# Trunk of S5/conv block, sparse attention block and routed expert layers

A Trainium2 kernel in Tile, and a series of changes to it. Each change is traced through the code, then its result is given.

The residual `h` stays in SBUF as two row tiles of 1024 columns, and each block adds its result to it in place. `even` projects with split float32r matmuls, interleaves the S5 generator `steps` with a gated convolution, and `odd` runs attention units fed by `quantum` and queued generator jobs; both finish through `Dense`. `moe` routes the rows, gathers them by one-hot matmuls with `Pm`, runs expert pairs from weight slabs in the ten-slot `ring`, and scatters back into `h`, with `overflow` behind a runtime `If`. `pe` accumulates in eight PSUM banks tagged `acc`, `mm`, `tp` and `o`, while `ac` and `ve` evacuate and compute, `po` computes in SBUF and `sy` loads. The code is written under `tc.manual_schedule()`, and Tile supplies the semaphores and passes a slot on only after the earlier tile's accesses.

## The inputs

The reference program's inputs, by name, type and shape:

~~~text
x: float32 [1, 256, 1024]
ev_norm_mix: float32 [1, 1024]
ev_w_in: float32 [1, 1024, 2560]
ev_w_out: float32 [1, 1024, 1024]
s5_lam_re: float32 [1, 16, 64]
s5_lam_im: float32 [1, 16, 64]
s5_log_dt: float32 [1, 16]
s5_b_re: float32 [1, 16, 64, 16]
s5_b_im: float32 [1, 16, 64, 16]
s5_c_re: float32 [1, 16, 16, 64]
s5_c_im: float32 [1, 16, 16, 64]
s5_d: float32 [1, 256]
s5_w_glu: float32 [1, 256, 256]
conv_w: float32 [1, 3, 768]
conv_b: float32 [1, 768]
od_norm_mix: float32 [1, 1024]
od_w_in: float32 [1, 1024, 2340]
od_w_out: float32 [1, 1024, 1024]
moba_q_norm: float32 [1, 64]
moba_k_norm: float32 [1, 64]
nsa_q_norm: float32 [1, 64]
nsa_kcmp_norm: float32 [1, 64]
nsa_ksel_norm: float32 [1, 64]
nsa_kwin_norm: float32 [1, 64]
cmp_pe_k: float32 [1, 32, 64]
cmp_w1_k: float32 [1, 2048, 256]
cmp_w2_k: float32 [1, 256, 64]
cmp_pe_v: float32 [1, 32, 64]
cmp_w1_v: float32 [1, 2048, 256]
cmp_w2_v: float32 [1, 256, 64]
moe_norm: float32 [2, 1024]
moe_w_group: float32 [2, 1024, 4]
moe_b_group: float32 [2, 4]
moe_w_expert: float32 [2, 1024, 16]
moe_b_expert: float32 [2, 16]
moe_w_gate: float32 [2, 16, 1024, 256]
moe_w_up: float32 [2, 16, 1024, 256]
moe_w_down: float32 [2, 16, 256, 1024]
~~~

## The kernel

This version passes the check below. Parts that the changes do not touch are left out, as marked.

~~~python
import math
from contextlib import ExitStack
import concourse.bass as bass
import concourse.tile as tile
from concourse import mybir
from concourse._compat import with_exitstack
F32 = mybir.dt.float32
F32R = mybir.dt.float32r
BF = mybir.dt.bfloat16
I32 = mybir.dt.int32
AF = mybir.ActivationFunctionType
OP = mybir.AluOpType
AX = mybir.AxisListType
EPS = 1e-6
RND = 12582912.0
LOG2E = 1.4426950408889634
LN2H, LN2L = 0.693359375, -2.12194440e-4
EXPC = (1 / 720, 1 / 120, 1 / 24, 1 / 6, 0.5, 1.0, 1.0)
NEG = -1e30
P = 128
_CST = {}
_SML = {}
_S5 = {}
def _table(d, items):
    o = 0
    for n, w in items:
        d[n] = (o, w)
        o += w
    return o
NCST = _table(_CST, [("tri", 128), ("iota", 64), ("cmask", 128), ("m01", 32), ("blk", 128), ("rep", 192), ("bm", 6),
                     ("least", 16), ("sel", 20)])
NSM0 = 8 * 3 + 12 + 32 + 128
NSML = _table(_SML, [("ldt", 8), ("lr", 8), ("li", 8), ("trig", 12), ("gcol", 32), ("ident", 128),
                     ("d", 2), ("cw", 18), ("cb", 6), ("gain", 6),
                     ("rb", 40), ("wr", 320), ("pe", 32), ("w2", 256)])
NS5 = _table(_S5, [("b", 256), ("c", 256), ("glu", 512)])
EV_SPLIT = 'vvvvvvvvvvvvvvvvvvvv'
EV_STEPS = '0000000001111111111221111000'
EV_CONV = 'vvvvvv'
OD_SPLIT = 'vvvvvvvvvvvvvvppvvpppvvppppppppppppp'
OD_ORDER = 'T0 S3 C1 M3 E2 Q V-1 D'
EV_OUT_POOL = ()
OD_OUT_POOL = (1, 3, 5, 9, 11, 13)
OD_WAIT = {1: 3, 3: 3, 4: 2, 5: 3, 6: 1, 7: 3}
FIX = 6
OD_SLABS = [(0, 512), (512, 292), (804, 512), (1316, 512), (1828, 512)]
@with_exitstack
def tile_trunk(ctx: ExitStack, tc: tile.TileContext, x, cst, sml, s5c, ev_w_in, ev_w_out, od_w_in, od_w_out,
# ... lines 49 to 51 left out
    cpool = ctx.enter_context(tc.tile_pool(name="consts", bufs=1))
    ring = ctx.enter_context(tc.tile_pool(name="ring", bufs=10))
    big = ctx.enter_context(tc.tile_pool(name="big", bufs=1))
    psum = ctx.enter_context(tc.tile_pool(name="psum", bufs=2, space=bass.MemoryType.PSUM))
    def ps(tag, shape, dt=F32):
        return psum.tile(shape, dt, name=tag, tag=tag, bufs={"acc": 3, "mm": 2, "tp": 2, "o": 1}[tag])
    ctx.enter_context(tc.manual_schedule())
    h = big.tile([P, 2, 1024], F32, name="h")
    S = cpool.tile([P, NSML], F32, name="sml")
    C = cpool.tile([P, NCST], F32, name="cst")
    sy.dma_start(S[:, :NSM0], sml[:, :NSM0])
    def load_x(f):
        v = slice(f * 512, (f + 1) * 512)
        sy.dma_start(h[:, :, v], x[:, v].rearrange("(t p) n -> p t n", p=P))
    load_x(0)
    def cs(n):
        o, w = _CST[n]
        return C[:, o:o + w]
    def sm(n):
        o, w = _SML[n]
        return S[:, o:o + w]
    ident = sm("ident")
    zero = cpool.tile([P, P], BF, name="zero")
    ve.memset(zero, 0.0)
    spare = cpool.tile([P, 1], F32, name="spare")
    ve.memset(spare, 1.0)
    gcol = sm("gcol").rearrange("p (i c) -> p i c", i=4)
    def slab():
        return ring.tile([P, 2048], F32, name="slab")
# ... lines 81 to 108 left out
    def expert(w, l, e):
        return w[l, e] if isinstance(e, int) else w[l, bass.ds(e, 1)].rearrange("o a b -> (o a) b")
    def load_expert(l, e, s=None):
        return [load_half(l, e, m, slab() if s is None else s[m]) for m in range(2)]
# ... lines 113 to 124 left out
    MAGIC = float(0x5F3759DF)
    half = [slice(0, 64), slice(64, 128)]
    def rsq2(pool, y, v, shape, eng=None):
        e = eng or ve
        t = [pool.tile(list(shape), F32, name=f"rsq{i}_{len(shape)}_{shape[-1]}", bufs=2) for i in range(2)]
        e.tensor_scalar(y.bitcast(I32), v.bitcast(I32), -0.5, MAGIC, op0=OP.mult, op1=OP.add)
        e.tensor_scalar(t[0], v, -0.5, None, op0=OP.mult)
        for _ in range(3):
            e.tensor_tensor(t[1], y, y, op=OP.mult)
            e.tensor_tensor(t[1], t[1], t[0], op=OP.mult)
            if eng:
                e.tensor_scalar(t[1], t[1], 1.5, None, op0=OP.add)
                e.tensor_tensor(y, t[1], y, op=OP.mult)
            else:
                e.scalar_tensor_tensor(y, t[1], 1.5, y, op0=OP.add, op1=OP.mult)
    def sumsq(ss, t):
        junk = big.tile([P, 1024], BF, name="junk")
        ac.activation(junk, h[:, t], AF.Square, accum_out=ss[:, t:t + 1])
    def rstd(ss, eng=None):
        rs = big.tile([P, 2], F32, name="rs", bufs=2)
# ... lines 145 to 147 left out
    def root_rstd(ss, rs):
        e = [big.tile([P, 2], F32, name=f"rt{i}", bufs=2) for i in range(2)]
        ve.scalar_tensor_tensor(ss[:, 0], ss[:, 1], 1.0 / 1024, ss[:, 0], op0=OP.mult, op1=OP.add)
        ac.activation(e[0], ss[:, 0], AF.Sqrt)
        yield
        ve.reciprocal(rs, e[0])
        ve.tensor_tensor(e[1], rs, rs, op=OP.mult)
        ve.scalar_tensor_tensor(e[1], e[1], -0.5, ss[:, 0], op0=OP.mult, op1=OP.mult)
        ve.scalar_tensor_tensor(rs, e[1], 1.5, rs, op0=OP.add, op1=OP.mult)
    def new_ss():
        return big.tile([P, 2], F32, name="ss", bufs=2)
    def split(hi, lo, src, eng=None):
        ac.activation(hi, src, AF.Copy)
        (eng or ve).tensor_tensor(lo, src, hi.bitcast(F32), op=OP.subtract)
    def copy(i, o, s):
        if i % 2:
            ac.activation(o, s, AF.Copy)
        else:
            ve.tensor_copy(o, s)
    def col(v, c):
        return v[:, c * P:(c + 1) * P]
    def h_T(i):
        xh = big.tile([P, 8, 256], F32R, name="xh")
        xl = big.tile([P, 8, 256], F32R, name="xl")
# ... lines 172 to 193 left out
    def late_consts():
        nonlocal identb, trib, cmaskb, onesb, wr
        identb = cpool.tile([P, P], BF, name="identb")
        po.tensor_copy(identb, ident)
        trib = cpool.tile([P, P], BF, name="trib")
        po.tensor_copy(trib, cs("tri"))
        cmaskb = cpool.tile([P, P], BF, name="cmaskb")
        po.tensor_copy(cmaskb, cs("cmask"))
        onesb = cpool.tile([P, P], BF, name="onesb")
# ... lines 203 to 209 left out
    def even():
        with tc.tile_pool(name="even", bufs=1, reuse_waits="tile") as sp:
            order = [("u", 0), ("u", 1)] + [(k, j) for j in range(6) for k in ("xc", "gc", "gb")]
            W, slabs = {}, {}
            def weights(i):
                if i < 20:
                    wh = sp.tile([P, 8, P], F32R, name="w", bufs=6)
                    wl = sp.tile([P, 8, P], F32R, name="w", bufs=6)
                    W[i] = [wh, wl]
                    if i:
                        parts(i, 0, 8)
# ... lines 221 to 237 left out
            xh, xl, more = h_T(0)
            def mm(i, c0, c1):
                if c0 == 0:
                    W[i].append(ps("mm" if i > 1 else "acc", [P, 256]))
# ... lines 242 to 260 left out
            rB = sp.tile([P, 2, 256], F32, name="rB")
            yh = big.tile([P, 8, 256], F32R, name="yh")
            yl = big.tile([P, 8, 256], F32R, name="yl")
            uT = sp.tile([P, 2, 256], F32, name="uT")
            z = sp.tile([P, 258], F32, name="z")
            ve.memset(z[:, 0:2], 0.0)
            st = {}
            tt = ve.tensor_tensor
            steps = s5.steps(yh, yl)
            at = {i: int(EV_STEPS[i]) for i in range(20)}
            dense = None
            for i, (k, j) in enumerate(order):
# ... lines 273 to 275 left out
                if k == "u":
                    st[j] = p
                    if j:
                        pr = ps("tp", [P, 256])
                        for t in range(2):
                            pe.transpose(pr[:, t * P:(t + 1) * P], rs[:, t:t + 1].to_broadcast([P, P]), ident)
                        ac.activation(rB[:, 0], pr, AF.Copy)
                        ac.activation(rB[:, 1], pr, AF.Square)
                        for t in range(2):
                            tt(uT[:, t], st[t], rB[:, 0], op=OP.mult)
                        s5.shuffle(uT)
                        slabs[4] = load_ev(4)
                        wo = load_out(ev_w_out)
                elif k == "xc":
                    st["xc"] = sp.tile([P, 256], F32, name="xc")
                    tt(st["xc"], p, rB[:, 1], op=OP.mult)
                elif k == "gc":
                    tt(z[:, 2:], p, st["xc"], op=OP.mult)
                    cv = sp.tile([P, 256], F32, name="cv")
                    cw, cb = sm("cw").rearrange("p (k j) -> p k j", k=3), sm("cb")
                    ac.activation(cv, z[:, 0:256], AF.Identity, scale=cw[:, 0, j:j + 1], bias=cb[:, j:j + 1])
                    ve.scalar_tensor_tensor(cv, z[:, 1:257], cw[:, 1, j:j + 1], cv, op0=OP.mult, op1=OP.add)
                    ve.scalar_tensor_tensor(cv, z[:, 2:258], cw[:, 2, j:j + 1], cv, op0=OP.mult, op1=OP.add)
                    (po if EV_CONV[j] == 'p' else ve).tensor_tensor(cv, cv, rB[:, 0], op=OP.mult)
                    st["cv"] = cv
                else:
                    y = sp.tile([P, 256], F32, name="yb", tag="xc")
                    tt(y, p, st["cv"], op=OP.mult)
                    split(yh[:, 2 + j], yl[:, 2 + j], y)
                if i == 17:
                    dense = Dense(lambda: sp.tile([P, 1024], F32R, name="w", bufs=6), 1024,
                                  [((2 + i) % 8, wo[i], 0) for i in range(8)], yh, yl, EV_OUT_POOL)
                if i > 17:
                    dense.weights(2)
                for _ in range(at.get(i, 0)):
                    next(steps)
            go = lambda n: [next(steps) for _ in range(n)]
            bank = {(t, f): ps("o" if t * f else "acc", [P, 512]) for t in range(2) for f in range(2)}
            hooks = {i: (lambda i=i: go(int(EV_STEPS[20 + i]))) for i in range(8)}
            dense.run(0, 8, bank, 2, hooks, 2, 2, router_in)
    class Dense:
        def __init__(s, alloc, n, units, yh, yl, pool):
            s.alloc, s.n, s.units, s.yh, s.yl, s.pool, s.W, s.done = alloc, n, units, yh, yl, pool, {}, 0
        def weights(s, k):
            while s.done < min(k, len(s.units)):
                _, v, o = s.units[s.done]
                wh, wl = s.alloc(), s.alloc()
                ac.activation(wh, v[:, o:o + s.n], AF.Copy)
                (po if s.done in s.pool else ve).tensor_tensor(wl, v[:, o:o + s.n], wh.bitcast(F32), op=OP.subtract)
                s.W[s.done] = wh, wl
                s.done += 1
        def mm(s, i, t, acc, first, last, fs=None):
            c = s.units[i][0]
            wh, wl = s.W[i]
            for m, (a, b) in enumerate(((s.yh, wh), (s.yl, wh), (s.yh, wl))):
                for f in fs or range(s.n // 512):
                    pe.matmul(acc[t, f], a[:, c, t * P:(t + 1) * P], b[:, f * 512:(f + 1) * 512],
                              start=(first and m == 0), stop=(last and m == 2))
        def run(s, i0, i1, acc, ahead, hooks, tail, n_last, last):
            for i in range(i0, i1 - tail):
                s.weights(i + ahead)
                if i in hooks:
                    hooks[i]()
                for t in range(2):
                    s.mm(i, t, acc, i == i0, i == i1 - 1)
            s.weights(i1)
            ac.activation(spare, spare, AF.Sqrt)
            fs = range(s.n // 512)
            for t, bank in [(0, fs)] + [(1, [f]) for f in fs]:
                for i in range(i1 - tail, i1):
                    if t and bank[0] == fs[-1] and i == i1 - n_last:
                        last()
                    s.mm(i, t, acc, i == i0, i == i1 - 1, bank)
                for f in bank:
                    s.add(t, f, acc)
        def add(s, t, f, acc):
            o = s.units[-1][2] if s.n == 512 else f * 512
            v = h[:, t, o:o + 512]
            ve.tensor_tensor(v, v, acc[t, f], op=OP.add)
            if not t or o < 512:
                half_sum(t, o // 512)
            if not t and o:
                x_in["xh"] = big.tile([P, 2, 8, P], F32R, name="xhm", tag="xh")
                first_part(0)
    class S5:
        def __init__(s, sp):
            s.sp = sp
        def first(s):
            sp = s.sp
            s.T = T = lambda n, shape=(P, 8), dt=F32: sp.tile(list(shape), dt, name=n)
# ... lines 366 to 370 left out
            for i in range(4):
# ... lines 372 to 376 left out
                quarter.append(c)
            for i, (c0, c1) in enumerate(zip((LOG2E, LN2H, LN2L, 0.0, 0.0), [2.0 / math.pi] + quarter)):
                ve.memset(s.rc[:, i, 0:1], c0)
                ve.memset(s.rc[:, i, 1:2], c1)
            ve.memset(s.one[:, 0:1], -1.0)
            ve.memset(s.one[:, 1:2], 0.0)
            s.Bk = T("s5Bk", (P, 8, 4, 32))
            s.Z = [T(f"s5Z{i}", (P, 2, 8, 32)) for i in range(2)]
            s.mt = T("s5mt", (P, 8, 64))
            s.Cb = T("s5Cb", (P, 2, 8, 32))
            po.memset(s.Cb, 0.0)
            po.memset(s.Bk, 0.0)
            for v in s.Z:
                po.memset(v, 0.0)
            po.memset(s.mt, 0.0)
            s.dt = T("s5dt")
            r, n, bits, o = T("s5r0"), T("s5n0"), T("s5b0", dt=I32), s.dt
            ts, stt = ve.tensor_scalar, ve.scalar_tensor_tensor
            ve.tensor_copy(s.co[:, 2:, 1:3], sm("trig").rearrange("p (k i) -> p k i", i=2))
# ... lines 396 to 412 left out
        def load(s):
            s.cw = s.sp.tile([P, NS5], F32, name="s5c")
            sy.dma_start(s.cw, s5c)
            s.glu = s.cw[:, _S5["glu"][0]:][:, :_S5["glu"][1]]
        def prep(s):
            T = s.T
# ... lines 419 to 426 left out
            W = T("s5W", (P, 4, 8))
# ... lines 428 to 487 left out
            w12 = s.sp.tile([P, 2, 4, 8, 16], F32, name="s5w", tag="s5X")
# ... lines 489 to 501 left out
            E = T("s5E", (P, 2, 8, 64))
# ... lines 503 to 530 left out
            yield
            s.Oc = Oc = s.sp.tile([P, 4, 2, 8, 16], F32, name="s5Oc", tag="s5Bc")
            for r, (i, j) in enumerate(((s.cc[:, 0], s.nci), (s.nci, s.cc[:, 0]))):
                tt(w1, vk(4, i), ak(4, 0), op=OP.mult)
                tt(w2, vk(4, j), ak(4, 1), op=OP.mult)
                tt(Oc[:, :, r], w1, w2, op=OP.subtract if r else OP.add)
        def shuffle(s, uT):
            sp = s.sp
            s.uT = uT
            uS = sp.tile([P, 2, 4, 64], F32, name="uS")
            ve.tensor_copy(uS, uT.rearrange("p i (c s) -> p i s c", s=4))
            s.u4 = u4 = sp.tile([P, 9, 64], F32, name="u4")
            ve.memset(u4[:, 8], 0.0)
            for k in range(4):
                for m in range(4):
                    sy.dma_start(u4[32 * k:32 * k + 32, m:8:4], uS[32 * m:32 * m + 32, :, 3 - k])
        def spread(s, v, i):
            Z = s.Z[i % 2]
            for q in range(2):
                sl, o = slice(64 * q, 64 * q + 64), slice(16 * q, 16 * q + 16)
                copy(1, Z[sl, :, :, o].rearrange("p r a h -> p (r a) h"), v[sl].rearrange("p r a h -> p (r a) h"))
            return Z
        def steps(s, yh, yl):
# ... lines 554 to 567 left out
            for r in range(2):
                for a0 in (0, 4):
                    p = ps("tp", [P, 4, P])
                    for a in range(4):
                        pe.transpose(p[:, a], s.Bk[:, a0 + a].rearrange("p k h -> p (k h)"), ident)
                    ac.activation(s.ET[:, r, a0:a0 + 4], p, AF.Copy)
                if r == 0:
                    rows(1)
# ... lines 576 to 581 left out
            D = sp.tile([P, 2, 8, 64], F32, name="s5D", tag="s5Bk")
            t12 = sp.tile([P, 2, 2, 8, 64], F32, name="s5t", tag="s5ET")
            for r in range(2):
                for i in range(2):
                    ac.activation(D[:, r, 4 * i:4 * i + 4], banks[r][i][:, :, 0:64], AF.Copy)
            s.K = T("s5K", (P, 2, 4, P))
            Z = [s.spread(s.Bc[:, l], l) for l in range(2)]
            yield
            pk = [ps("tp", [P, 4, P]) for _ in range(2)]
            def lag(l):
                for i in range(2):
                    f = lambda v: v[:, 4 * i:4 * i + 4].rearrange("p a h -> p (a h)")
                    pe.matmul(pk[i][:, l], f(Z[l][:, 0]), f(Cb[:, 0]), start=True, stop=False)
                    pe.matmul(pk[i][:, l], f(Z[l][:, 1]), f(Cb[:, 1]), start=False, stop=True)
            for l in range(2):
                lag(l)
            Z += [s.spread(s.Bc[:, l], l) for l in (2, 3)]
            yield
            for l in (2, 3):
                lag(l)
            for i in range(2):
                tt(s.K[:, i], pk[i], cs("blk")[:, None, :].to_broadcast([P, 4, P]), op=OP.mult)
                ve.scalar_tensor_tensor(s.K[:, i, 0], ident, sm("d")[:, i:i + 1], s.K[:, i, 0],
                                        op0=OP.mult, op1=OP.add)
            next(s.tail, None)
            yield
            turn = lambda o, v, r: tt(o, v, s.E[:, r:r + 1].to_broadcast([P, 2, 8, 64]), op=OP.mult)
            turn(t12[:, 0], D, 0)
            yield
            turn(t12[:, 1], D, 1)
            yield
            tt(D[:, 0], t12[:, 0, 0], t12[:, 1, 1], op=OP.add)
            tt(D[:, 1], t12[:, 0, 1], t12[:, 1, 0], op=OP.subtract)
            yield
            flat = lambda v: v.rearrange("p a c -> p (a c)")
            for r in range(2):
                ve.tensor_tensor_scan(flat(t12[:, 0, r]), flat(s.mt), flat(D[:, r]), 0.0, op0=OP.mult, op1=OP.add)
                yield
            X = T("s5X", (P, 2, 8, 65))
# ... lines 621 to 628 left out
            Z = [s.spread(s.Oc[:, t], t) for t in range(2)]
# ... lines 630 to 643 left out
            for t in range(2):
                out(t)
            Z += [s.spread(s.Oc[:, t], t) for t in (2, 3)]
            yield
            for t in (2, 3):
                out(t)
            yT = sp.tile([P, 2, 256], F32, name="s5yT", tag="uS")
# ... lines 651 to 654 left out
            for m in range(2):
                p = ps("tp", [P, 256])
                for k in range(2):
                    pe.matmul(p, glu[:, k, m * P:(m + 1) * P], yT[:, k], start=(k == 0), stop=(k == 1))
                sg = sp.tile([P, 256], F32, name="s5g", tag=f"s5Z{m}")
                ac.activation(sg, p, AF.Sigmoid)
                tt(sg, sg, yT[:, m], op=OP.mult)
                split(yh[:, m], yl[:, m], sg)
            yield
    def odd():
        with tc.tile_pool(name="odd", bufs=1, reuse_waits="tile") as sp:
            T = lambda n, shape, dt=F32, bufs=1, tag=None: sp.tile(list(shape), dt, name=n, bufs=bufs, tag=tag or n)
            tt, ts, tr, stt = ve.tensor_tensor, ve.tensor_scalar, ve.tensor_reduce, ve.scalar_tensor_tensor
            gk_m, gkc, gks, gkw = [sm("gain")[:, i:i + 1] for i in (1, 3, 4, 5)]
            slabs = {0: load_od(0), 2: load_od(2)}
            w1 = []
            for src in (cw1k, cw1v):
                w1.append([])
                for k in range(2):
                    s = slab().rearrange("p (j n) -> p j n", j=8)
                    sy.dma_start(s, src[k * 1024:(k + 1) * 1024, :].rearrange("(j p) n -> p j n", p=P))
                    w1[-1].append(s)
            slabs[1] = load_od(1)
            jobs = []
            def work():
                for j in list(jobs):
                    if next(j, jobs) is jobs:
                        jobs.remove(j)
# ... lines 683 to 697 left out
            def quantum():
# ... lines 699 to 719 left out
                work()
            def quanta(n):
                for _ in range(n):
                    quantum()
            fl = big.tile([P, 2, 16, 64], F32, name="fl", tag="yh")
# ... lines 725 to 749 left out
            def keys(i):
# ... lines 751 to 753 left out
                N = []
# ... lines 755 to 812 left out
            E = big.tile([P, 2048], F32, name="early", tag="yl")
# ... lines 814 to 817 left out
            pev = sm("pe").rearrange("p (i j) -> p i j", i=2)
            w2 = sm("w2").rearrange("p (i c n) -> p i c n", i=2, c=2)
            po.tensor_copy(w2c, w2.rearrange("p i c n -> p c i n"))
            kcS, vpad = T("kcS", (P, 224), F32R), T("vpad", (96, 2, 6, 64))
            po.memset(kcS.bitcast(F32), 0.0)
            def blocks(i):
                for t in range(2):
                    ac.activation(kd[:, t], heads(acc[i][t])[:, :, None, :].to_broadcast([P, 4, 2, 64]), AF.Copy,
                                  scale=rs[:, t:t + 1])
                yield
                for i in range(2):
                    p = ps("tp", [P, 2, 2, P])
                    for hd in range(2):
                        for t in range(2):
                            pe.transpose(p[:, hd, t], kd[:, t, 2 * i + hd].rearrange("p a d -> p (a d)"), ident)
                    for r in range(2):
                        v = p[half[r]]
# ... lines 835 to 838 left out
            def compressed(ph):
                ac.activation(hid, ph, AF.Gelu_apprx_tanh)
                yield
                p = ps("tp", [P, 2, P])
                for c in range(2):
                    pe.transpose(p[:, c], hid[:, c * P:(c + 1) * P], ident)
                ve.tensor_copy(hT, p)
                yield
                p = ps("tp", [P, P])
                for c in range(2):
                    pe.matmul(p, hT[:, c], w2c[:, c].rearrange("p i n -> p (i n)"), start=(c == 0), stop=(c == 1))
                ac.activation(kc, p, AF.Copy)
                css, crs, sq = T("css", (P, 1)), T("crs", (P, 1)), T("csq", (P, 64), tag="hn", bufs=3)
                ac.activation(sq, p[:, 0:64], AF.Square, accum_out=css)
                po.tensor_scalar(css, css, 1.0 / 64, EPS, op0=OP.mult, op1=OP.add)
                rsq2(sp, crs, css, (P, 1), po)
                for _ in range(2):
                    yield
                ts(kn, kc[0:64, None, 0:64].to_broadcast([64, 2, 64]), crs[0:64], None, op0=OP.mult)
                yield
                p = ps("tp", [P, 512])
                pe.transpose(p[:, 0:64], kn.rearrange("p c d -> p (c d)"), ident[0:64, 0:64])
                rep = cs("rep").rearrange("p (h m) -> p h m", h=2)
                for hd in range(2):
                    pe.matmul(p[0:96, 128 + 128 * hd:256 + 128 * hd], rep[:, hd], kc, start=True, stop=True,
                              skip_group_check=True)
                v = p[:, 0:64].rearrange("p (h n) -> p h n", h=2)[:, :, 0:16]
                o = kcS[:, 0:64].rearrange("p (h m n) -> p h m n", h=2, m=2)
                ac.activation(o[:, :, 0], v, AF.Copy, scale=gkc)
                stt(o[:, :, 1], v, gkc, o[:, :, 0].bitcast(F32), op0=OP.mult, op1=OP.subtract)
                for hd in range(2):
                    tt(vpad[:, hd], p[0:96, None, 192 + 128 * hd:256 + 128 * hd].to_broadcast([96, 6, 64]),
                       cs("bm")[0:96, :, None].to_broadcast([96, 6, 64]), op=OP.mult)
                yield
                yield from batch(3)
# ... lines 874 to 922 left out
            U = [{} for _ in units]
            ready = set()
            O = {}
# ... lines 926 to 984 left out
            def values(u):
# ... lines 986 to 1004 left out
                if t == 1:
# ... lines 1006 to 1009 left out
                    c = (2 + g) % 8
                    split(yh[:, c], yl[:, c], o)
                    ready.add(g)
            after.update({0: blocks(0), 1: keys(1), 7: keys(7), 2: plain_values(2), 8: plain_values(8)})
            after.update({i: queries(i) for i in (3, 4, 5, 6)})
            quanta(9)
            ph = ps("o", [P, 256])
            for j in range(16):
                for i in range(2):
                    pe.matmul(ph[half[i]], fl[:, i, j], w1[i][j // 8][:, j % 8], start=(j == 0), stop=(j == 15),
                              tile_position=(0, 64 * i))
                if j % 4 == 3:
                    work()
            jobs.append(compressed(ph))
            quanta(4)
            yh = big.tile([P, 8, 256], F32R, name="yh")
            yl = big.tile([P, 8, 256], F32R, name="yl")
            dense, nd = None, 0
            for i in range(-3, nu + 1):
                for c in OD_ORDER.split():
                    if c == 'Q':
                        quanta(3 if i == -3 else 1)
                    elif c == 'D':
                        if dense and nd < 8 and nd in ready:
                            dense.weights(nd + 3)
                            for t in range(2):
# ... lines 1036 to 1059 left out
    x_in = {}
    def turn_h(t, c0, n, tag, eng):
        q = ps(tag, [P, 4, P])[:, :n]
        for c in range(n):
            pe.transpose(q[:, c], col(h[:, t], c0 + c), ident)
        copy(eng, x_in["xT"][:, c0:c0 + n, t * P:(t + 1) * P], q)
    def half_sum(t, f):
        if t + f == 0:
            x_in["ss"] = big.tile([P, 2, 2], F32, name="ssm")
        junk = big.tile([P, 1024], BF, name="junk")
        ac.activation(junk[:, :512], h[:, t, f * 512:(f + 1) * 512], AF.Square, accum_out=x_in["ss"][:, f, t:t + 1])
    def first_part(t):
        ac.activation(x_in["xh"][:, t], h[:, t].rearrange("k (c p) -> k c p", c=8), AF.Copy)
    def router_in():
        x_in["xT"] = big.tile([P, 8, 256], F32, name="xT", tag="xl")
        turn_h(0, 0, 4, "mm", 0)
    def moe(l, out_of):
        with tc.tile_pool(name=f"moe{l}", bufs=1, reuse_waits="tile") as sp:
            T = lambda n, shape, dt=F32, bufs=1: sp.tile(list(shape), dt, name=n, bufs=bufs)
# ... lines 1079 to 1082 left out
            L = T("L", (P, 2, 20))
            rb = sm("rb").rearrange("p (l n) -> p l n", l=2)[:, l]
            pT = T("pT", (P, 2, P))
            xl = big.tile([P, 2, 8, P], F32R, name="xlm", tag="yh")
            def lo(t, e):
                v = h[:, t].rearrange("k (c p) -> k c p", c=8)
                e.tensor_tensor(xl[:, t], v, xh[:, t].bitcast(F32), op=OP.subtract)
            def logits(t):
                part = ps("acc", [P, P])
                for c in range(8):
                    o, g = 20 * (8 * l + c), 32 * (c % 4)
                    pe.matmul(part[g:g + 32], wr[:, o:o + 32], xT[:, c, t * P:(t + 1) * P], start=(c < 4), stop=(c > 3),
                              tile_position=(0, g))
                copy(t, pT[:, t], part)
            ss, xT, xh = x_in["ss"], x_in["xT"], x_in["xh"]
            lo(0, po)
            turn_h(0, 4, 4, "mm", 1)
            half_sum(1, 1)
            turn_h(1, 0, 4, "tp", 0)
            turn_h(1, 4, 2, "tp", 0)
            turn_h(1, 6, 2, "acc", 1)
            first_part(1)
            ve.tensor_scalar(ss[:, 0], ss[:, 0], 1.0 / 1024, EPS, op0=OP.mult, op1=OP.add)
            rs = big.tile([P, 2], F32, name="rs", bufs=2)
            root = root_rstd(ss, rs)
            next(root)
            logits(0)
            for _ in root:
                pass
            logits(1)
            for t in range(2):
                p = ps("tp", [P, 20])
                pe.matmul(p, pT[:, t], cs("sel"), start=True, stop=True)
                ve.scalar_tensor_tensor(L[:, t], p, rs[:, t:t + 1], rb, op0=OP.mult, op1=OP.add)
            gl = L[:, :, 0:4]
            el = L[:, :, 4:20].rearrange("p t (g e) -> p t g e", g=4)
# ... lines 1119 to 1121 left out
            beat = T("beat", (P, 10, 4, 4))
            tt(beat, vj, vi, op=OP.subtract)
            tt(beat, beat, cs("least").rearrange("p (i j) -> p i j", i=4)[:, None].to_broadcast([P, 10, 4, 4]), op=OP.is_ge)
            rank = T("rank", (P, 2, 5, 4))
            tr(rank.rearrange("p t s i -> p (t s) i")[:, :, :, None], beat, axis=AX.X, op=OP.add)
# ... lines 1127 to 1130 left out
            M = T("M", (P, 2, 4, 4), BF)
# ... lines 1132 to 1147 left out
            def places(a, b):
                n, w = b - a, 64 if a < 12 else 32
                o = 64 * a if a < 12 else 768 + 32 * (a - 12)
                for t in range(2):
                    v = sl[:, t, a:b] if a < FIX else sd[:, t, a - FIX:b - FIX]
                    tt(Pm[:, t, o:o + n * w].rearrange("p (e s) -> p e s", e=n), v[:, :, None].to_broadcast([P, n, w]),
                       cs("iota")[:, None, 0:w].to_broadcast([P, n, w]), op=OP.is_equal)
# ... lines 1155 to 1158 left out
            def arrange():
                n, key, r, b = T("n", (P, 16)), T("key", (P, nd)), T("r", (P, nd)), T("b", (P, nd))
                io = lambda i: cs("iota")[:, i:i + nd]
                ve.tensor_copy(n, pc[:, 2])
                stt(key, n[:, FIX:], 16.0, io(0), op0=OP.mult, op1=OP.add)
                x = T("order", (P, nd, nd))
                tt(x, key[:, :, None].to_broadcast([P, nd, nd]), key[:, None, :].to_broadcast([P, nd, nd]), op=OP.is_gt)
                tr(r[:, :, None], x, axis=AX.X, op=OP.add)
                ts(b, r, 3.5, 32.0, op0=OP.is_lt, op1=OP.mult)
                stt(r, b, 10.0 / 32, r, op0=OP.mult, op1=OP.add)
                tt(Q, io(3)[:, :, None].to_broadcast([P, nd, nd]), r[:, None, :].to_broadcast([P, nd, nd]), op=OP.is_equal)
                tt(x, Q, io(FIX - 1)[:, None, :].to_broadcast([P, nd, nd]), op=OP.mult)
                tr(key[:, :, None], x, axis=AX.X, op=OP.add)
                ve.tensor_copy(ids, key)
                turned(sd, sl[:, :, FIX:])
                tt(n[:, FIX:], n[:, FIX:], b, op=OP.add)
                tr(nmax, n, axis=AX.X, op=OP.max)
                ve.tensor_copy(slx, sl)
                tt(slx[:, :, FIX:], slx[:, :, FIX:], b[:, None, :].to_broadcast([P, 2, nd]), op=OP.add)
            places(0, 4)
            lo(1, ve)
            O, Gf = T("O", (P, 2, 2, 4, 4)), T("G", (P, 2, 16))
            def gate_values():
                gm, ge = T("gm", (P, 2, 1)), T("ge", (P, 2, 4))
                tr(gm, gl, axis=AX.X, op=OP.max)
                tt(ge, gl, gm.to_broadcast([P, 2, 4]), op=OP.subtract)
                for t in range(2):
                    stt(O[:, 0, t], re[:, t], 0.5, ogb[:, t], op0=OP.is_lt, op1=OP.mult)
                tt(O[:, 1], M, O[:, 0], op=OP.subtract)
                Of = O.rearrange("p k t g e -> p k t (g e)")
                ov, m = T("ov", (P, 2, 2, 16)), T("m", (P, 2, 2))
                tt(ov, Of, L[:, None, :, 4:20].to_broadcast([P, 2, 2, 16]), op=OP.mult)
                tr(m[:, :, :, None], ov, axis=AX.X, op=OP.add)
                w = T("w", (P, 4, 2))
                tt(w[:, 0], m[:, 1], m[:, 0], op=OP.subtract)
                ac.activation(ge, ge, AF.Exp)
                ac.activation(w[:, 0], w[:, 0], AF.Exp)
                tr(w[:, 1, :, None], ge, axis=AX.X, op=OP.add)
                ts(w[:, 2], w[:, 0], 1.0, None, op0=OP.add)
                tt(w[:, 1], w[:, 1], w[:, 2], op=OP.mult)
                ve.reciprocal(w[:, 2], w[:, 1])
                tt(w[:, 3], w[:, 2], w[:, 0], op=OP.mult)
                tt(ov, Of, w[:, 2:4, :, None].to_broadcast([P, 2, 2, 16]), op=OP.mult)
                tt(Gf, ov[:, 0], ov[:, 1], op=OP.add)
                Gp = T("Gp", (P, 2, 16))
                ve.tensor_copy(Gp[:, :, 0:FIX], Gf[:, :, 0:FIX])
                turned(Gp[:, :, FIX:], Gf[:, :, FIX:])
                for o, v in ((0, Gp), (32, rs[:, :, None])):
                    n = v.shape[2]
                    ve.tensor_copy(Gs[:, :, o:o + n], v)
                    tt(Gs[:, :, o + n:o + 2 * n], v, Gs[:, :, o:o + n].bitcast(F32), op=OP.subtract)
            gs, rsl = T("gs", (P, 7)), T("rsl", (P, 7))
            PT = T("PT", (P, 7, 2, P), F32R)
            pair = lambda t, j: Pm[:, t, P * j:P * j + P]
            def gates():
                places(12, 16)
                p = ps("tp", [P, 512])
                for j in range(7):
                    for t in range(2):
                        pe.matmul(p[:, 34 * j:34 * j + 192], pair(t, j), Gs[:, t], start=(t == 0), stop=(t == 1))
                for k in range(2):
                    v = p[64 * k:64 * k + 64]
                    d = bass.AP(tensor=v.tensor, offset=v.offset + k, ap=[v.ap[0], [36, 6], [16, 2]])
                    tr(gs[64 * k:64 * k + 64, 0:6, None], d, axis=AX.X, op=OP.add)
                for k in range(4):
                    v = p[32 * k:32 * k + 32]
                    d = bass.AP(tensor=v.tensor, offset=v.offset + 34 * 6 + 12 + k, ap=[v.ap[0], [1, 1], [16, 2]])
                    tr(gs[32 * k:32 * k + 32, 6:7, None], d, axis=AX.X, op=OP.add)
                d = bass.AP(tensor=p.tensor, offset=p.offset + 32, ap=[p.ap[0], [34, 7], [1, 2]])
                tr(rsl[:, :, None], d, axis=AX.X, op=OP.add)
                tt(gs, gs, rsl, op=OP.mult)
            xgs = {}
            def gather(g, c0, c1):
                if c0 == 0:
                    xgs[g] = T("xg", (P, 8, 256), bufs=2)
                n_ = 256 if g < 3 else 128
                p = [ps("tp", [P, 2, 256])[:, :, :n_] for c in range(c0, c1, 2)]
                for n, t, v in ((0, 0, xh), (0, 1, xh), (1, 0, xl), (1, 1, xl)):
                    for c in range(c0, c1):
                        b, d = divmod(c - c0, 2)
                        pe.matmul(p[b][:, d], v[:, t, c], Pm[:, t, 256 * g:256 * g + n_],
                                  start=(n + d + t == 0), stop=(n + t == 2), skip_group_check=True)
                for c in range(c0, c1):
                    b, d = divmod(c - c0, 2)
                    w = gcl[:, c:c + 1]
                    if b == 0:
                        ac.activation(xgs[g][:, c, :n_], p[b][:, d], AF.Copy, scale=w)
                    else:
                        ts(xgs[g][:, c, :n_], p[b][:, d], w, None, op0=OP.mult)
            def ptrans(g):
                p = ps("tp", [P, 2, 2, P])
                n = 2 if g < 3 else 1
                for jj in range(n):
                    for t in range(2):
                        pe.transpose(p[:, jj, t], pair(t, 2 * g + jj).bitcast(F32), ident)
                ac.activation(PT[:, 2 * g:2 * g + n], p[:, :n], AF.Copy)
            wgu, wd, pgu, ys = {}, {}, {}, {}
            who = {}
# ... lines 1257 to 1263 left out
            def loads(j):
                if j == 2:
                    x = spare_slabs()
                    wgu[j] = [load_expert(l, e, x[2 * k:2 * k + 2]) for k, e in enumerate(of(j))]
                elif j == 4:
                    wgu[j] = [load_expert(l, of(j)[0])]
                    wgu[6] = [[load_half(l, e, 0, x)] for e, x in zip(of(6), spare_slabs())]
                    wgu[j].append(load_expert(l, of(j)[1]))
                elif j == 6:
                    for k, e in enumerate(of(j)):
                        wgu[j][k].append(load_half(l, e, 1, slab()))
                elif j < 7:
                    wgu[j] = [load_expert(l, e) for e in of(j)]
            def downs(j):
                wd[j] = load_down(l, of(j))
            def up(j, c0=0, c1=8):
                if c0 == 0:
                    pgu[j] = ps("mm", [P, 2, 256])
                p = pgu[j]
                n = len(wgu[j])
                w = P // n
                for c in range(c0, c1):
                    for k in range(n):
                        o = P * (j % 2) + w * k
                        pe.matmul(p[w * k:w * k + w], xgs[j // 2][:, c, o:o + w], wgu[j][k][c // 4][:, :, c % 4],
                                  start=(c == 0), stop=(c == 7), tile_position=(0, w * k))
            def act(j):
                p = pgu.pop(j)
                si = T("si", (P, 256), bufs=2)
                ac.activation(si, p[:, 0], AF.Silu, scale=rsl[:, j:j + 1])
                a = T("act", (P, 2, P), bufs=2)
                ve.scalar_tensor_tensor(a, p[:, 1].rearrange("k (p c) -> k c p", c=2), gs[:, j:j + 1],
                                        si.rearrange("k (p c) -> k c p", c=2), op0=OP.mult, op1=OP.mult)
                return a
            def turn(j, a):
                pt = ps("tp", [P, 2, P])
                for c in range(2):
                    pe.transpose(pt[:, c], a[:, c], ident)
                aT = T("aT", (P, 2, P), bufs=2)
                ve.tensor_copy(aT, pt)
                return aT
            def down(j, f):
                if f == 0:
                    ys[j] = [big.tile([P, 2, 512], F32R, name=n + "p", tag=n) for n in ("xl", "yl")]
                py = ps("acc" if f else "o", [P, 512])
                n = len(wd[j])
                w = P // n
                for c in range(2):
                    for k in range(n):
                        v = slice(w * k, w * k + w)
                        pe.matmul(py[v], aT[:, c, v], wd[j][k][:, c, f * 512:(f + 1) * 512],
                                  start=(c == 0), stop=(c == 1), tile_position=(0, w * k))
                split(ys[j][0][:, f], ys[j][1][:, f], py)
            def scatter(j, f, q=None, first=True, last=True):
                yh, yl = ys[j]
                q = q or [ps("acc", [P, 512]) for t in range(2)]
                for n, v in enumerate((yh, yl)):
                    for t in range(2):
                        pe.matmul(q[t], PT[:, j, t], v[:, f], start=(first and n == 0), stop=(last and n == 1))
                for t in range(2 * last):
                    v = h[:, t, f * 512:(f + 1) * 512]
                    tt(v, v, q[t], op=OP.add)
                    if out_of and j == 6:
                        sy.dma_start(out[t * P:(t + 1) * P, f * 512:(f + 1) * 512], v)
                return q
            warm(2)
            loads(0)
            loads(1)
            downs(0)
            loads(2)
            gather(0, 0, 4)
            gather(0, 4, 8)
            up(0)
            arrange()
            gate_values()
            up(1, 0, 4)
            places(4, 6)
            places(6, 12)
            gates()
            ptrans(0)
            up(1, 4, 8)
            downs(1)
            cnt = nc.values_load(nmax[0:1, 0:1], min_val=0, max_val=288)
            with tc.If(cnt > 64):
                overflow(sp, l, xT, slx, Gf, rs, T("xg", (P, 8, 256), bufs=2))
            a = act(0)
            for j in range(6):
                g = j // 2
                more = j % 2 == 0
                if j:
                    loads(j + 2)
                    downs(j + 1)
                    up(j + 1)
                else:
                    gather(1, 0, 4)
                aT = turn(j, a)
                if j:
                    scatter(j - 1, 0)
                a = act(j + 1)
                if j and more:
                    gather(g + 1, 0, 4)
                down(j, 0)
                if j:
                    scatter(j - 1, 1)
                down(j, 1)
                if more:
                    gather(g + 1, 4, 8)
                else:
                    ptrans(g + 1)
# ... lines 1373 to 1379 left out
    def overflow(sp, l, xT, sl, Gf, rs, xfree):
        T = lambda n, shape, dt=F32, bufs=1: sp.tile(list(shape), dt, name=n, bufs=bufs)
# ... lines 1382 to 1387 left out
        with tc.For_i(0, 16, 1) as e:
            fw = [big.tile([P, 2048], F32, name="fw0", tag="yl"), xfree.rearrange("p c n -> p (c n)")]
# ... lines 1390 to 1410 left out
            fd = big.tile([P, 2048], F32, name="fd", tag="yl")
# ... lines 1412 to 1424 left out
def _layout(i):
# ... lines 1426 to 1430 left out
    def hid(v):
        return v.reshape(*v.shape[:-1], P, 8).swapaxes(-1, -2).reshape(v.shape)
# ... lines 1433 to 1460 left out
    put(sml, _SML, "gain", np.stack([np.tile(f[n_][0], 2) for n_ in (
# ... lines 1462 to 1489 left out
def kernel(**inputs):
# ... lines 1491 to 1495 left out
    for name, a in _layout(inputs).items():
        a = np.ascontiguousarray(a)
        arrays[f"in_{name}_dram"] = a
        args.append(nc.dram_tensor(f"in_{name}_dram", a.shape, mybir.dt.from_np(a.dtype), kind="ExternalInput").ap())
    args.append(nc.dram_tensor("out_0_dram", (256, 1024), F32, kind="ExternalOutput").ap())
# ... lines 1501 to 1505 left out
~~~

## The check

Each version is built for the chip and then run in the instruction-level simulator with its race detector on. The run must end, and the outputs must be finite and agree with the reference within bounds. A version can fail by a data race (a PSUM bank conflict among them), a semaphore race, a deadlock, NaN or inf, wrong values, a read of memory that it has not written, or a refusal by the build. The simulator fills memory that was never written with NaN and refuses most reads of bytes that still belong to an earlier tile. Tile gives a tile its slot at its first write; tiles of one tag take their slots in the order in which the code first writes them, while other ready work may be reordered; a deadlock over slots is found when the kernel is built.

## Change 1, to the kernel above

~~~diff
--- before.py
+++ after.py
@@ -35,8 +35,7 @@
                      ("rb", 40), ("wr", 320), ("pe", 32), ("w2", 256)])
 NS5 = _table(_S5, [("b", 256), ("c", 256), ("glu", 512)])
 EV_SPLIT = 'vvvvvvvvvvvvvvvvvvvv'
-EV_STEPS = '0000000001111111111221111000'
-EV_CONV = 'vvvvvv'
+EV_STEPS = '0000000000111111010122211100'
 OD_SPLIT = 'vvvvvvvvvvvvvvppvvpppvvppppppppppppp'
 OD_ORDER = 'T0 S3 C1 M3 E2 Q V-1 D'
 EV_OUT_POOL = ()
@@ -281,6 +280,13 @@
                             pe.transpose(pr[:, t * P:(t + 1) * P], rs[:, t:t + 1].to_broadcast([P, P]), ident)
                         ac.activation(rB[:, 0], pr, AF.Copy)
                         ac.activation(rB[:, 1], pr, AF.Square)
+                        inv = sp.tile([P, 2], F32, name="inv")
+                        ve.reciprocal(inv, rs)
+                        pr = ps("tp", [P, 256])
+                        for t in range(2):
+                            pe.transpose(pr[:, t * P:(t + 1) * P], inv[:, t:t + 1].to_broadcast([P, P]), ident)
+                        s5.rms = big.tile([P, 512], F32, name="rms", tag="junk")[:, :256]
+                        ac.activation(s5.rms, pr, AF.Copy)
                         for t in range(2):
                             tt(uT[:, t], st[t], rB[:, 0], op=OP.mult)
                         s5.shuffle(uT)
@@ -296,7 +302,6 @@
                     ac.activation(cv, z[:, 0:256], AF.Identity, scale=cw[:, 0, j:j + 1], bias=cb[:, j:j + 1])
                     ve.scalar_tensor_tensor(cv, z[:, 1:257], cw[:, 1, j:j + 1], cv, op0=OP.mult, op1=OP.add)
                     ve.scalar_tensor_tensor(cv, z[:, 2:258], cw[:, 2, j:j + 1], cv, op0=OP.mult, op1=OP.add)
-                    (po if EV_CONV[j] == 'p' else ve).tensor_tensor(cv, cv, rB[:, 0], op=OP.mult)
                     st["cv"] = cv
                 else:
                     y = sp.tile([P, 256], F32, name="yb", tag="xc")
@@ -304,7 +309,7 @@
                     split(yh[:, 2 + j], yl[:, 2 + j], y)
                 if i == 17:
                     dense = Dense(lambda: sp.tile([P, 1024], F32R, name="w", bufs=6), 1024,
-                                  [((2 + i) % 8, wo[i], 0) for i in range(8)], yh, yl, EV_OUT_POOL)
+                                  [((2 + i) % 8, wo[i], 0) for i in range(8)], yh, yl, EV_OUT_POOL, rs)
                 if i > 17:
                     dense.weights(2)
                 for _ in range(at.get(i, 0)):
@@ -314,8 +319,9 @@
             hooks = {i: (lambda i=i: go(int(EV_STEPS[20 + i]))) for i in range(8)}
             dense.run(0, 8, bank, 2, hooks, 2, 2, router_in)
     class Dense:
-        def __init__(s, alloc, n, units, yh, yl, pool):
+        def __init__(s, alloc, n, units, yh, yl, pool, scale=None):
             s.alloc, s.n, s.units, s.yh, s.yl, s.pool, s.W, s.done = alloc, n, units, yh, yl, pool, {}, 0
+            s.scale = scale
         def weights(s, k):
             while s.done < min(k, len(s.units)):
                 _, v, o = s.units[s.done]
@@ -351,7 +357,10 @@
         def add(s, t, f, acc):
             o = s.units[-1][2] if s.n == 512 else f * 512
             v = h[:, t, o:o + 512]
-            ve.tensor_tensor(v, v, acc[t, f], op=OP.add)
+            if s.scale is None:
+                ve.tensor_tensor(v, v, acc[t, f], op=OP.add)
+            else:
+                ve.scalar_tensor_tensor(v, acc[t, f], s.scale[:, t:t + 1], v, op0=OP.mult, op1=OP.add)
             if not t or o < 512:
                 half_sum(t, o // 512)
             if not t and o:
@@ -383,12 +392,14 @@
             s.Bk = T("s5Bk", (P, 8, 4, 32))
             s.Z = [T(f"s5Z{i}", (P, 2, 8, 32)) for i in range(2)]
             s.mt = T("s5mt", (P, 8, 64))
+            s.K = T("s5K", (P, 2, 4, P))
             s.Cb = T("s5Cb", (P, 2, 8, 32))
             po.memset(s.Cb, 0.0)
             po.memset(s.Bk, 0.0)
             for v in s.Z:
                 po.memset(v, 0.0)
             po.memset(s.mt, 0.0)
+            po.memset(s.K, 0.0)
             s.dt = T("s5dt")
             r, n, bits, o = T("s5r0"), T("s5n0"), T("s5b0", dt=I32), s.dt
             ts, stt = ve.tensor_scalar, ve.scalar_tensor_tensor
@@ -531,9 +542,12 @@
             yield
             s.Oc = Oc = s.sp.tile([P, 4, 2, 8, 16], F32, name="s5Oc", tag="s5Bc")
             for r, (i, j) in enumerate(((s.cc[:, 0], s.nci), (s.nci, s.cc[:, 0]))):
-                tt(w1, vk(4, i), ak(4, 0), op=OP.mult)
-                tt(w2, vk(4, j), ak(4, 1), op=OP.mult)
-                tt(Oc[:, :, r], w1, w2, op=OP.subtract if r else OP.add)
+                for k in (0, 2):
+                    v = slice(k, k + 2)
+                    a2 = lambda n: A[:, v, n, :, None].to_broadcast([P, 2, 8, 16])
+                    tt(w1[:, v], vk(2, i), a2(0), op=OP.mult)
+                    tt(w2[:, v], vk(2, j), a2(1), op=OP.mult)
+                    tt(Oc[:, v, r], w1[:, v], w2[:, v], op=OP.subtract if r else OP.add)
         def shuffle(s, uT):
             sp = s.sp
             s.uT = uT
@@ -584,7 +598,6 @@
             for r in range(2):
                 for i in range(2):
                     ac.activation(D[:, r, 4 * i:4 * i + 4], banks[r][i][:, :, 0:64], AF.Copy)
-            s.K = T("s5K", (P, 2, 4, P))
             Z = [s.spread(s.Bc[:, l], l) for l in range(2)]
             yield
             pk = [ps("tp", [P, 4, P]) for _ in range(2)]
@@ -600,7 +613,9 @@
             for l in (2, 3):
                 lag(l)
             for i in range(2):
-                tt(s.K[:, i], pk[i], cs("blk")[:, None, :].to_broadcast([P, 4, P]), op=OP.mult)
+                for m in range(4):
+                    sl = slice(32 * m, 32 * m + 32)
+                    ac.activation(s.K[sl, i, :, sl], pk[i][sl, :, sl], AF.Copy)
                 ve.scalar_tensor_tensor(s.K[:, i, 0], ident, sm("d")[:, i:i + 1], s.K[:, i, 0],
                                         op0=OP.mult, op1=OP.add)
             next(s.tail, None)
@@ -659,6 +674,7 @@
                 sg = sp.tile([P, 256], F32, name="s5g", tag=f"s5Z{m}")
                 ac.activation(sg, p, AF.Sigmoid)
                 tt(sg, sg, yT[:, m], op=OP.mult)
+                tt(sg, sg, s.rms, op=OP.mult)
                 split(yh[:, m], yl[:, m], sg)
             yield
     def odd():
~~~

This change moves the even block's row rstd out of the conv branch into `Dense.add`, multiplies the S5 output by `s.rms`, builds `s.K` from copied diagonal blocks, computes `Oc` in halves and rewrites `EV_STEPS`. Two things are to be checked: whether `s.rms` keeps the `junk` slot until its last read, and whether the new `EV_STEPS` advances `steps` through its last segment before `dense` reads `yh[:, 0:2]`.

`s.rms` is cut from a [P, 512] float32 tile, 2048 bytes per partition, the size of the other `junk` tiles with 1024 bf16 elements. It is written in the second `u` step, and its one reader, `tt(sg, sg, s.rms, op=OP.mult)`, stands in the last segment of `steps`. The next printed `junk` tile comes from `half_sum`, called in `Dense.add` behind the tail's matmuls. The slot is kept long enough.

The old `EV_STEPS` makes 18 calls of `next(steps)`. The final `yield` directly follows the loop with `split(yh[:, m], yl[:, m], sg)`, so the passing kernel, which exhausts nothing and reads `yh[:, 0:2]` written, ends its last segment at call 18.

The diff removes no `yield` from `steps`. The new string gives eight calls in the loop over `order` and 2+2+2+1+1+1 = nine in hooks 0 to 5, so 17. The last segment never runs. Unit 6 has chunk `(2 + 6) % 8`, so its tail matmul reads `yh[:, 0]`, which nothing wrote. `yl[:, 0]` is missing too, but `s.mm` lists `s.yh` first.

Verdict: it reads memory that it has not written, or goes out of bounds.

Result: the version read memory that it had not written, or went out of bounds.

~~~text
RuntimeError: Attempt to read data for sbuf tensor yh_405 (id: 71) accessed memory that's uninitialized
~~~

## Change 2, to the kernel above

~~~diff
--- before.py
+++ after.py
@@ -1354,13 +1354,11 @@
                     loads(j + 2)
                     downs(j + 1)
                     up(j + 1)
-                else:
-                    gather(1, 0, 4)
                 aT = turn(j, a)
                 if j:
                     scatter(j - 1, 0)
                 a = act(j + 1)
-                if j and more:
+                if more:
                     gather(g + 1, 0, 4)
                 down(j, 0)
                 if j:
~~~

This change moves `gather(1, 0, 4)` in the first pass of the expert loop from before `turn(0, a)` to after `act(1)`, where the other even passes already gather. Two things are to be checked: whether `xgs[1]` takes its `xg` slot and is filled completely before `up(2)` reads it, and whether the two `tp` slots are released in time in the new order of `turn` and `gather`.

In pass 0, `more` is true and `g` is 0, so the moved call is again `gather(1, 0, 4)`. It creates `xgs[1]` and fills chunks 0 to 3; `gather(g + 1, 4, 8)`, after `down(j, 1)`, fills 4 to 7. `up(2)` comes in pass 1, behind both. Tag `xg` has two slots, and the earlier users, `xgs[0]` with its last read in `up(1, 4, 8)` and the tile handed to `overflow`, both stand ahead of the loop. For `j` above 0 the two conditions are equal, so `xgs[1]` is whole before its reader.

`turn(0, a)` takes one `tp` tile, and `ve.tensor_copy(aT, pt)` frees it. Of PSUM, `act(1)` reads an `mm` tile only. `gather` then opens two `tp` tiles, and on `ve` that copy stands ahead of the `ts` evacuations, so nothing it needs waits for `gather`. Four evacuations free both tiles before `gather(1, 4, 8)` opens two more, and `down` between them uses `o` and `acc`. At no point does a third `tp` tile have to be live beside two unread ones.

Verdict: it passes the check.

Result: the version passed the check.

## Change 3, on top of change 2

~~~diff
--- before.py
+++ after.py
@@ -1095,13 +1095,11 @@
                               tile_position=(0, g))
                 copy(t, pT[:, t], part)
             ss, xT, xh = x_in["ss"], x_in["xT"], x_in["xh"]
-            lo(0, po)
             turn_h(0, 4, 4, "mm", 1)
             half_sum(1, 1)
             turn_h(1, 0, 4, "tp", 0)
             turn_h(1, 4, 2, "tp", 0)
             turn_h(1, 6, 2, "acc", 1)
-            first_part(1)
             ve.tensor_scalar(ss[:, 0], ss[:, 0], 1.0 / 1024, EPS, op0=OP.mult, op1=OP.add)
             rs = big.tile([P, 2], F32, name="rs", bufs=2)
             root = root_rstd(ss, rs)
@@ -1110,6 +1108,7 @@
             for _ in root:
                 pass
             logits(1)
+            first_part(1)
             for t in range(2):
                 p = ps("tp", [P, 20])
                 pe.matmul(p, pT[:, t], cs("sel"), start=True, stop=True)
@@ -1177,6 +1176,7 @@
                 tt(slx[:, :, FIX:], slx[:, :, FIX:], b[:, None, :].to_broadcast([P, 2, nd]), op=OP.add)
             places(0, 4)
             lo(1, ve)
+            lo(0, ve)
             O, Gf = T("O", (P, 2, 2, 4, 4)), T("G", (P, 2, 16))
             def gate_values():
                 gm, ge = T("gm", (P, 2, 1)), T("ge", (P, 2, 4))
@@ -1232,8 +1232,9 @@
                 if c0 == 0:
                     xgs[g] = T("xg", (P, 8, 256), bufs=2)
                 n_ = 256 if g < 3 else 128
-                p = [ps("tp", [P, 2, 256])[:, :, :n_] for c in range(c0, c1, 2)]
-                for n, t, v in ((0, 0, xh), (0, 1, xh), (1, 0, xl), (1, 1, xl)):
+                p = [ps("tp" if c - c0 < 4 else "acc", [P, 512]).rearrange("p (d n) -> p d n", d=2)[:, :, :n_]
+                     for c in range(c0, c1, 2)]
+                for n, t, v in ((0, 0, xh), (0, 1, xh), (1, 1, xl), (1, 0, xl)):
                     for c in range(c0, c1):
                         b, d = divmod(c - c0, 2)
                         pe.matmul(p[b][:, d], v[:, t, c], Pm[:, t, 256 * g:256 * g + n_],
@@ -1241,7 +1242,7 @@
                 for c in range(c0, c1):
                     b, d = divmod(c - c0, 2)
                     w = gcl[:, c:c + 1]
-                    if b == 0:
+                    if b % 2 == 0:
                         ac.activation(xgs[g][:, c, :n_], p[b][:, d], AF.Copy, scale=w)
                     else:
                         ts(xgs[g][:, c, :n_], p[b][:, d], w, None, op0=OP.mult)
@@ -1331,8 +1332,7 @@
             loads(1)
             downs(0)
             loads(2)
-            gather(0, 0, 4)
-            gather(0, 4, 8)
+            gather(0, 0, 8)
             up(0)
             arrange()
             gate_values()
@@ -1341,12 +1341,12 @@
             places(6, 12)
             gates()
             ptrans(0)
-            up(1, 4, 8)
             downs(1)
             cnt = nc.values_load(nmax[0:1, 0:1], min_val=0, max_val=288)
             with tc.If(cnt > 64):
                 overflow(sp, l, xT, slx, Gf, rs, T("xg", (P, 8, 256), bufs=2))
             a = act(0)
+            up(1, 4, 8)
             for j in range(6):
                 g = j // 2
                 more = j % 2 == 0
~~~

This change runs `lo(0)` on `ve` after `lo(1, ve)`, delays `first_part(1)`, gathers group 0 in one call over `tp` and `acc`, swaps the two `xl` passes, and moves `up(1, 4, 8)` behind `overflow` and `act(0)`. Two things are to be checked: whether `gather`'s start and stop flags fit the new pass order, and whether `pgu[1]` and its operands stay intact across the `If`.

`start=(n + d + t == 0)` holds only in pass (0, 0, xh) at `d` equal to 0. By the PSUM page of the Trainium skill, that clears the written-bits of the whole 2 KiB bank, so `d` equal to 1 first overwrites and every later pass adds. `stop=(n + t == 2)` now marks pass three, (1, 1, xl), but the page gives that flag no effect, so (1, 0, xl) still adds. `gather(0, 0, 8)` opens two `tp` and two `acc` tiles, within two and three slots. `first_part(1)`, `lo(1, ve)` and `lo(0, ve)` all precede it, so both operands are written.

`up(1, 0, 4)` starts `pgu[1]` and `up(1, 4, 8)` stops it at chunk 7. `act(0)` and `act(1)` stood behind the `If` already, so both `mm` slots were held through it before; each tile fills one bank, and a start in another bank leaves its bits alone. `xgs[0]` and the `overflow` tile take the two `xg` slots. `wgu[1]` keeps its slabs until read, while `up(0)`, ahead of `downs(1)`, has finished with the four of `wgu[0]`.

Verdict: it passes the check.

Result: the version passed the check.

## Change 4, to the kernel above

~~~diff
--- before.py
+++ after.py
@@ -1241,7 +1241,7 @@
                 for c in range(c0, c1):
                     b, d = divmod(c - c0, 2)
                     w = gcl[:, c:c + 1]
-                    if b == 0:
+                    if b % 2 == 0:
                         ac.activation(xgs[g][:, c, :n_], p[b][:, d], AF.Copy, scale=w)
                     else:
                         ts(xgs[g][:, c, :n_], p[b][:, d], w, None, op0=OP.mult)
@@ -1331,8 +1331,7 @@
             loads(1)
             downs(0)
             loads(2)
-            gather(0, 0, 4)
-            gather(0, 4, 8)
+            gather(0, 0, 8)
             up(0)
             arrange()
             gate_values()
~~~

This change replaces `gather(0, 0, 4)` and `gather(0, 4, 8)` with one `gather(0, 0, 8)`, and picks the evacuating engine by `b % 2`. Two things are to be checked: whether every chunk of `xgs[0]` is scaled and copied out once before `up(0)`, and whether the `tp` tiles that one call accumulates into at the same time fit that tag's two slots.

With `c0` equal to 0 and `c1` equal to 8, `divmod(c - c0, 2)` gives `b` from 0 to 3. `ac` takes chunks 0, 1, 4 and 5, `ve` takes 2, 3, 6 and 7, each with its own `gcl[:, c:c + 1]`, and all eight lines precede `up(0)`. As written, each chunk is scaled and copied out once.

The list `p` now holds four tiles of `ps("tp", [P, 2, 256])`, and `tp` has `bufs` 2. The outer loop runs over four passes and the inner loop over all eight chunks. In the first pass, chunks 0 to 3 write `p[0]` and `p[1]`, which take both slots. Chunk 4 is the first write of `p[2]` and needs a third.

A slot comes free only when `p[0]` or `p[1]` is evacuated, and those copies need passes two to four of the same tile. On `pe` these matmuls stand behind the chunk 4 matmul that waits, so the circle is closed. `up(0)` never runs either: the eight slabs of `loads(0)` and `loads(1)` stay unread in the ten-slot `ring`, and later loads into it stall as well.

Verdict: it deadlocks.

Result: the version deadlocked.

~~~text
DeadlockException: Deadlock detected!
Tile tp_1590 (needed by I-1596, InstMatmult from kernel.py::1239) is waiting for a slot of tag 'tp' (without tag= or offset=, a tile's tag is its name) of pool 'psum' (bufs=2); all of that tag's slots are held by tp_1588, tp_1589.
Tile slab_1754 (needed by I-1755, InstDMACopy from kernel.py::122) is waiting for a slot of tag 'slab' (without tag= or offset=, a tile's tag is its name) of pool 'ring' (bufs=10); all of that tag's slots are held by slab_1547, slab_1550, slab_1553, slab_1556, slab_1559, slab_1562, slab_1565, slab_1568, slab_1571, slab_1573.
If the tiles on a line above must be live at the same time, raise bufs= for their tag or give some of them another tag.
  line 1500, in kernel: with tile.TileContext(nc) as tc:
~~~
